# Seven-product scheduling of the early input projections: the combinations of pair 8 kept in unused blocks of the transposed input, new unit orders and fill counts, and the last convolution tap moved to ScalarE

A Trainium2 kernel in Tile, reviewed for correctness before it was run.

## The reference

~~~python
import math, functools
import jax, jax.numpy as jnp
from jax import lax
import numpy as np
D_MODEL = 4096
BATCH = 1
SEQ = 256
DEPTH = 1
CHUNK = 64
LEFT_CHUNKS = 8
BAND = LEFT_CHUNKS + 1
ATT_WIDTH = D_MODEL // 2
CONV_WIDTH = D_MODEL - ATT_WIDTH
N_HEADS = 16
HEAD_DIM = ATT_WIDTH // N_HEADS
MAX_REL = 256
CONV_K = 31
PLE_DIM = 256
EPS = 1e-6
NEG_INF = -1e30
IN_COLS = 4 * ATT_WIDTH + 3 * CONV_WIDTH
kernel_name = "hymba_chunked_attn_conformer_conv_block"
def rms_norm(x, g):
    xf = x.astype(jnp.float32)
    y = xf * lax.rsqrt(jnp.mean(xf * xf, axis=-1, keepdims=True) + EPS)
    return (y * g.astype(jnp.float32)).astype(x.dtype)
def layer_norm(x, g, b):
    xf = x.astype(jnp.float32)
    mu = jnp.mean(xf, axis=-1, keepdims=True)
    xc = xf - mu
    var = jnp.mean(xc * xc, axis=-1, keepdims=True)
    y = xc * lax.rsqrt(var + EPS) * g.astype(jnp.float32) + b.astype(jnp.float32)
    return y.astype(x.dtype)
def rel_bias(table):
    i = np.arange(CHUNK)[:, None, None]
    j = np.arange(BAND)[None, :, None]
    k = np.arange(CHUNK)[None, None, :]
    dist = (LEFT_CHUNKS - j) * CHUNK + i - k
    idx = np.clip(dist, -MAX_REL, MAX_REL) + MAX_REL
    return table[:, idx].astype(jnp.float32)
def chunked_attention(q, k, v, table):
    B, T, H, Dh = q.shape
    NC = T // CHUNK
    qc = (q * (Dh ** -0.5)).reshape(B, NC, CHUNK, H, Dh)
    pad = ((0, 0), (LEFT_CHUNKS * CHUNK, 0), (0, 0), (0, 0))
    kc = jnp.pad(k, pad).reshape(B, NC + LEFT_CHUNKS, CHUNK, H, Dh)
    vc = jnp.pad(v, pad).reshape(B, NC + LEFT_CHUNKS, CHUNK, H, Dh)
    s = jnp.stack(
        [jnp.einsum('bcqhd,bckhd->bhcqk', qc, kc[:, j:j + NC],
                    preferred_element_type=jnp.float32) for j in range(BAND)],
        axis=4)
    s = s + rel_bias(table)[None, :, None]
    valid = (np.arange(NC)[:, None] - LEFT_CHUNKS + np.arange(BAND)[None, :]) >= 0
    s = jnp.where(valid[None, None, :, None, :, None], s, NEG_INF)
    pr = jax.nn.softmax(s.reshape(B, H, NC, CHUNK, BAND * CHUNK), axis=-1)
    pr = pr.reshape(B, H, NC, CHUNK, BAND, CHUNK).astype(v.dtype)
    o = functools.reduce(
        lambda acc, t: acc + t,
        [jnp.einsum('bhcqk,bckhd->bcqhd', pr[:, :, :, :, j], vc[:, j:j + NC]) for j in range(BAND)])
    return o.reshape(B, T, H * Dh)
def conv_module(a, g, w_dw, b_dw, ln_g, ln_b, w_pw, b_pw):
    u = a * jax.nn.sigmoid(g)
    u = jnp.pad(u, ((0, 0), (CONV_K - 1, 0), (0, 0)))
    u = lax.conv_general_dilated(
        u, w_dw[:, None, :], window_strides=(1,), padding='VALID',
        dimension_numbers=('NWC', 'WIO', 'NWC'),
        feature_group_count=CONV_WIDTH) + b_dw
    u = jax.nn.silu(layer_norm(u, ln_g, ln_b))
    return u @ w_pw + b_pw
def setup_inputs(seed: int = 0) -> dict:
    key = jax.random.key(seed)
    ks = jax.random.split(key, 20)
    n = jax.random.normal
    f = jnp.float32
    return {
        "x": n(ks[0], (BATCH, SEQ, D_MODEL), f),
        "p": n(ks[1], (DEPTH, BATCH, SEQ, PLE_DIM), f),
        "norm_in_g": 1.0 + 0.05 * n(ks[2], (DEPTH, D_MODEL), f),
        "w_in": n(ks[3], (DEPTH, D_MODEL, IN_COLS), f) * D_MODEL ** -0.5,
        "rel_table": 0.1 * n(ks[4], (DEPTH, N_HEADS, 2 * MAX_REL + 1), f),
        "w_dw": n(ks[5], (DEPTH, CONV_K, CONV_WIDTH), f) * CONV_K ** -0.5,
        "b_dw": 0.02 * n(ks[6], (DEPTH, CONV_WIDTH), f),
        "conv_ln_g": 1.0 + 0.05 * n(ks[7], (DEPTH, CONV_WIDTH), f),
        "conv_ln_b": 0.02 * n(ks[8], (DEPTH, CONV_WIDTH), f),
        "w_pw": n(ks[9], (DEPTH, CONV_WIDTH, CONV_WIDTH), f) * CONV_WIDTH ** -0.5,
        "b_pw": 0.02 * n(ks[10], (DEPTH, CONV_WIDTH), f),
        "attn_out_g": 1.0 + 0.05 * n(ks[11], (DEPTH, ATT_WIDTH), f),
        "conv_out_g": 1.0 + 0.05 * n(ks[12], (DEPTH, CONV_WIDTH), f),
        "w_out": n(ks[13], (DEPTH, D_MODEL, D_MODEL), f) * D_MODEL ** -0.5,
        "ple_norm_g": 1.0 + 0.05 * n(ks[14], (DEPTH, D_MODEL), f),
        "w_ple_gate": n(ks[15], (DEPTH, D_MODEL, D_MODEL), f) * D_MODEL ** -0.5,
        "b_ple_gate": 0.02 * n(ks[16], (DEPTH, D_MODEL), f),
        "w_ple": n(ks[17], (DEPTH, PLE_DIM, D_MODEL), f) * PLE_DIM ** -0.5,
        "final_g": 1.0 + 0.05 * n(ks[18], (D_MODEL,), f),
    }
def reference(x, p, norm_in_g, w_in, rel_table, w_dw, b_dw, conv_ln_g, conv_ln_b,
              w_pw, b_pw, attn_out_g, conv_out_g, w_out, ple_norm_g, w_ple_gate,
              b_ple_gate, w_ple, final_g):
    B, T, _ = x.shape
    h = x
    for i in range(DEPTH):
        xn = rms_norm(h, norm_in_g[i])
        proj = xn @ w_in[i]
        q, k, v, z_a, a_c, g_c, z_c = jnp.split(
            proj, np.cumsum([ATT_WIDTH] * 4 + [CONV_WIDTH] * 2)[:6].tolist(), axis=-1)
        shp = (B, T, N_HEADS, HEAD_DIM)
        y_a = chunked_attention(q.reshape(shp), k.reshape(shp), v.reshape(shp), rel_table[i])
        y_a = rms_norm(y_a, attn_out_g[i]) * jax.nn.silu(z_a)
        y_c = conv_module(a_c, g_c, w_dw[i], b_dw[i], conv_ln_g[i], conv_ln_b[i], w_pw[i], b_pw[i])
        y_c = rms_norm(y_c, conv_out_g[i]) * jax.nn.silu(z_c)
        h = h + jnp.concatenate([y_a, y_c], axis=-1) @ w_out[i]
        gate = jax.nn.sigmoid(rms_norm(h, ple_norm_g[i]) @ w_ple_gate[i] + b_ple_gate[i])
        h = h + gate * (p[i] @ w_ple[i])
    return rms_norm(h, final_g)
_drawn_inputs = setup_inputs
def setup_inputs(seed=0):
    import zlib
    import numpy as np
    out = dict(_drawn_inputs(seed))
    spreads = {}
    factors = {'b_dw': 3.814,
     'conv_ln_g': 2.827,
     'conv_ln_b': 8.0,
     'b_pw': 5.087,
     'attn_out_g': 3.434,
     'conv_out_g': 3.451,
     'ple_norm_g': 27.21,
     'b_ple_gate': 64.0}
    for name, (base, spread) in spreads.items():
        noise = np.random.default_rng([zlib.crc32(name.encode()), seed]).standard_normal(out[name].shape)
        drawn = base * np.exp(spread * noise) if base else spread * noise
        out[name] = __import__('jax').numpy.asarray(drawn.astype(out[name].dtype))
    for name, factor in factors.items():
        out[name] = (out[name] * factor).astype(out[name].dtype)
    return out
~~~

## The kernel before

This version passed the check below.

Parts that the change does not touch are left out, as marked.

~~~python
from collections import deque
from contextlib import ExitStack, contextmanager
from functools import partial
import concourse.bass as bass
import concourse.tile as tile
from concourse import mybir
from concourse.masks import make_identity
from concourse._compat import with_exitstack
F32 = mybir.dt.float32
F32R = mybir.dt.float32r
AF = mybir.ActivationFunctionType
ALU = mybir.AluOpType
AX = mybir.AxisListType
P = 128
NB = 512
KC = 2
WARM = (5, 3, 2)
EPS = 1e-6
NEG = -1e30
@with_exitstack
def hybrid_block(
    ctx: ExitStack,
# ... lines 23 to 43 left out
):
    nc = tc.nc
    _, T, D = x.shape
    NH = T // P
    AW = attn_out_g.shape[1]
    CW = conv_out_g.shape[1]
    H = rel_table.shape[1]
    HD = AW // H
    TAPS = w_dw.shape[1]
    PAD = TAPS - 1
    PLE = p.shape[3]
    KD = D // P
    KCW = CW // P
    GH = NB // HD
    MAXR = (rel_table.shape[2] - 1) // 2
    assert HD == P and NH == 2
    sides = [tc.nc.default_side, bass.opposite_side(tc.nc.default_side)]
    def pool(name, bufs, stack=ctx, side=0, **kw):
        return stack.enter_context(tc.tile_pool(name=name, bufs=bufs, side=sides[side], **kw))
# ... lines 63 to 73 left out
    def tmp_psum():
        return ps_tmp.tile([P, 512], F32, tag="tmp", name="tmp_ps")
    pin = tc.keep_in_program_order
    gin_rows = spool.tile([KD, P], F32, tag="s", name="gin_rows")
# ... lines 78 to 81 left out
    x_first = act.tile([P, NH, NB], F32, tag="act", name="xin")
# ... lines 83 to 88 left out
    w_first = [wpool.tile([P, 2, NB], F32, tag="w", name="wt") for _ in range(2)]
# ... lines 90 to 96 left out
    idle = spool.tile([P, NB], mybir.dt.bfloat16, tag="pT", name="idle")
    nc.vector.memset(idle, 0.0)
    idle_out = cpool.tile([P, 1], F32, name="idle_out")
# ... lines 100 to 105 left out
    ident = cpool.tile([P, P], F32, name="ident")
    make_identity(nc, ident)
    mean_w = spool.tile([P, P], F32, name="mean_w", bufs=1)
    nc.gpsimd.memset(mean_w, 1.0 / CW)
    mhalf = cpool.tile([P, NH], F32, name="mhalf")
# ... lines 111 to 117 left out
    g_in = cpool.tile([P, KD], F32, name="g_in")
    pin(nc.vector.tensor_copy(g_in, gin_ps[:, :KD]))
    def big_tile(pool=None):
        return (pool or big).tile([P, 4, 2, T], F32R, tag="big", name="big_t")
    def split_from_psum(dst, i, src, scale):
        hi, lo = dst[:, i, 0, :], dst[:, i, 1, :]
        return (
# ... lines 125 to 129 left out
    last_transpose = []
    def transposed(src, blocks, then=lambda ins: None):
        pt = tmp_psum()
        for i, b in enumerate(blocks):
# ... lines 134 to 147 left out
    def weight_parts(w, col, k0, kc, tiles=None):
        wt = wpool.tile([P, KC, NB], F32, tag="w", name="wt")
# ... lines 150 to 154 left out
    def part_tiles():
        return [wpool.tile([P, KC, NB], F32R, tag=tag, name=tag, bufs=3) for tag in ("wh", "wl")]
    def parts_of(wt, kc, tiles=None):
        if tiles is None:
            tiles = part_tiles()
# ... lines 160 to 168 left out
    def high_and_minus(wt):
        wh = wpool.tile([P, KC, NB], F32R, tag="wh", name="wh", bufs=3)
        nc.scalar.copy(wh, wt)
        low = spool.tile([P, KC, NB], F32R, tag="stage", name="low")
# ... lines 173 to 176 left out
    def queued_behind(made):
        with ExitStack() as queued:
            for ins in made:
                queued.enter_context(tc.issue_after(ins.ins))
            yield
    def accumulate(acc, h, lhs, kb, wh, wl, k, kblocks, then=lambda ins: None):
        t, i = lhs[kb // 4], kb % 4
        xh = t[:, i, 0, h * P : (h + 1) * P]
# ... lines 185 to 193 left out
    def product(w, col, lhs, kblocks, pool=None, tag="acc", fills=2):
        acc = [
            (pool or ps_acc).tile([P, NB], F32, tag=tag, name=f"acc{h}") for h in range(NH)
        ]
        for k0 in range(0, kblocks, KC):
            kc = min(KC, kblocks - k0)
            wh, wl = weight_parts(w, col, k0, kc)
            for k in range(kc):
                for h in range(NH):
                    accumulate(acc[h], h, lhs, k0 + k, wh, wl, k, kblocks)
            fill(fills)
        return acc
    def sum_rows():
        return [spool.tile([P, NB], F32, tag="row", name="comb", bufs=3) for _ in range(2)]
    def combined_parts(dst, at, s, a, a01, a11, g, then=lambda ins: None, at_places=None):
        a00, a10 = a[:, :P], a[:, P:]
        s3, s5, s2, s4 = (s[:, i * P : (i + 1) * P] for i in range(4))
        stt = nc.vector.scalar_tensor_tensor
        then(nc.vector.tensor_tensor(s3, a00, a10, ALU.subtract))
        then(stt(s5, a11, g, a10, ALU.mult, ALU.subtract))
        then(stt(s2, s5, -1.0, a00, ALU.mult, ALU.subtract))
        then(stt(s4, a01, g, s2, ALU.mult, ALU.add))
        def split():
            if at_places:
                for i, (hi, lo) in enumerate(at_places):
                    src = s[:, i * P : (i + 1) * P]
                    nc.scalar.copy(hi, src)
                    nc.vector.tensor_tensor(lo, src, hi.bitcast(F32), ALU.subtract)
                return
            hi, lo = dst[:, at : at + 2, 0, :], dst[:, at : at + 2, 1, :]
            src = s.rearrange("q (i t) -> q i t", t=T)
            then(nc.scalar.copy(hi, src))
            then(nc.vector.tensor_tensor(lo, src, hi.bitcast(F32), ALU.subtract))
        return split
    def combine(dst, at, pts, g):
        a, s = sum_rows()
        nc.scalar.activation(a[:, :T], pts[0], AF.Identity, scale=g[:, :1])
        combined_parts(dst, at, s, a[:, :T], pts[1][:, :P], pts[1][:, P:], g[:, 1:2])()
    def combine_again(dst, at, t, i, rows, then=lambda ins: None, at_places=None):
        a, s = rows
        then(
            nc.vector.tensor_tensor(
# ... lines 236 to 239 left out
        return combined_parts(
            dst, at, s, a[:, :T], a[:, T : T + P], a[:, T + P :], 1.0, then, at_places
        )
    def comb_tile(combs, n_kept=0):
        if len(combs) < D // NB // 2 - 1 + n_kept:
            combs.append(big_tile(more))
        else:
            combs.append(keep.tile([P, 4, 2, T], F32R, tag="comb", name="comb_t"))
    def operand(src, g, c, tiles, combs, pool=None, combined=True):
        t = big_tile(pool)
        if c % 2 == 0:
            comb_tile(combs)
        for pair in range(2):
# ... lines 253 to 256 left out
            if pair == 0 and combined:
                combine(combs[c // 2], 2 * (c % 2), pts, g[:, :2])
        tiles.append(t)
    def pair_parts(src):
        tiles = [upool.tile([P, 2, NB], F32R, tag=tag, name=tag) for tag in ("uh", "ul")]
        return parts_of(src, 2, tiles)[0]
    def units(text):
        return [
            (int(u.rstrip("*+-")), "".join(f for f in "*+" if f in u), "-" in u)
            for u in text.split()
        ]
    dense = units("1 0* 3 2* 5 4* 6* 7 8* 9 10* 11 12* 14* 13 15")
    denser = units("1 0* 3 2* 5 4* 13* 7- 6*- 8* 10*- 9 12* 14* 11 15")
    first = units("0 1 3 5 7 9 11 13 15 2* 8 4* 10 6* 12 14")
    early = units("1 3 5 0+ 7 9 2+ 11 13 4+ 15 8 6+ 10 12 14")
    early_five = units("1 3 5 0+ 7 9 2+ 11 4* 13 6+ 15 8* 10 12 14")
    early_six = units("1 3 5 0+ 7 2* 9 4+ 11 6* 13 8+ 15 10* 12 14")
    early_seven = units("1 3 5 0+ 7 2* 9 4+ 11 6* 13 8+ 10* 15 12* 14")
    early_fills = (5, 6, 1, 5, 6, 1, 5, 6, 1, 5, 6, 1, 2, 5, 5, 4)
    six_fills = (6, 6, 1, 5, 1, 5, 1, 5, 1, 5, 1, 5, 1, 6, 7, 7)
    seven_fills = (6, 6, 1, 5, 1, 5, 1, 5, 1, 5, 1, 2, 5, 2, 5, 7)
    norm = units("1 3 5 7 9 11 0+ 13 2* 15 4+ 8 6* 10 12 14")
    norm_fills = (7, 8, 8, 8, 6, 4, 2, 3, 2, 3, 2, 2, 0, 6, 5, 5)
    final = units("1 0* 3 2* 5 4* 6* 7 8* 9 10* 12* 11 13 14 15")
    late = units("1 3 5 7 9 11 13 15 0* 2 4* 6 8* 10* 12 14")
    def spare_places(tiles):
        return [[t[:, 0, q, P:] for q in range(2)] for t in tiles]
    places = {}
    def combine_into_places(pair, tiles):
        rows = sum_rows()
        places[pair] = spare_places(tiles[:4])
        t, i = tiles[pair // 2], pair % 2 * 2
        combine_again(None, None, t, i, rows, at_places=places[pair])()
    def mixed_product(
        w, col, lhs, comb, order, on_helpers, ahead=None, fills=(0,), on_begin=None, apart=NB,
        left=(), begin=None, after_sevens=lambda: None,
    ):
        c = [[ps_acc.tile([P, NB], F32, tag="acc", name=f"acc{h}{j}") for j in range(2)] for h in range(NH)]
        helper = {}
        begun, ends = set(), {}
        n_left = len(left) // 2
        for n, (_, seven, _) in enumerate(order[: len(order) - n_left]):
            for name in ("P1", "P5", "P6", "P7", "P2", "P3", "P4") if seven else ("P2", "P3", "P4", "X"):
                ends[name] = n
        banks = {"P2": c[0][0], "P3": c[0][1], "P4": c[1][0], "X": c[1][1]}
        made, held = [], []
        def add_left(h, js, out=None, cols=slice(None)):
            for m in range(0, len(held), 2):
                for j in js:
                    dst = c[h][j] if out is None else out[:, cols]
                    for i, (kb, (wh, wl)) in enumerate(held[m : m + 2]):
                        xh, xl = block(kb, h)
                        for kind, (a, b) in enumerate(((xh, wh), (xl, wh), (xh, wl))):
# ... lines 310 to 315 left out
                            )
        def add(name, x, w2, n, final, kinds=range(3), then=lambda ins: None):
            for kind in kinds:
                a, b = ((x[0], w2[0]), (x[1], w2[0]), (x[0], w2[1]))[kind]
# ... lines 320 to 327 left out
        def block(kb, h):
            t = lhs[kb // 4]
            return [t[:, kb % 4, q, h * P : (h + 1) * P] for q in range(2)]
        def add_plain(n, k, wh, wl, **kw):
            pair = order[n][0]
            for j in range(2):
                for h in range(NH):
                    name = (("P2", "P3"), ("P4", "X"))[h][j]
                    add(name, block(2 * pair + k, h), (wh[:, j], wl[:, j]), n, k == 1, **kw)
        waiting = []
        def add_waiting(n):
            while waiting and waiting[0][0] <= n:
                waiting.pop(0)[1]()
        sums = {}
        def sums_ahead(n):
            for m in range(n, min(n + 3, len(order))):
                if order[m][1] != "+" or m in sums:
                    continue
                ua = sums[m] = upool.tile([P, 2, NB], F32, tag="u", name="ua")
                rows = w[2 * order[m][0] * P : (2 * order[m][0] + 1) * P, :]
                step = P * rows.ap[0][0]
                def columns(first, step):
                    return bass.AP(
                        tensor=rows.tensor, offset=rows.offset + first,
                        ap=[list(rows.ap[0]), [step, 2], [1, NB]],
                    )
                nc.sync.dma_start(ua, columns(col + apart, 0))
                nc.gpsimd.dma_start(ua, columns(col, step + apart), accum_op=ALU.add)
        done, after = 0, ExitStack()
        if begin:
            done, behind = begin(add_plain)
            for ins in behind:
                after.enter_context(tc.issue_after(ins.ins))
        last_seven = max((n for n, (_, seven, _) in enumerate(order) if seven), default=None)
        for n, (pair, seven, by_dma) in enumerate(order):
            if n < done:
# ... lines 364 to 367 left out
            for k in range(2):
                wt = wpool.tile([P, 2, NB], F32, tag="w", name="wt")
# ... lines 370 to 374 left out
            sums_ahead(n)
            if n >= len(order) - n_left:
                for k in range(2):
                    tiles = left[2 * (n - len(order) + n_left) + k]
# ... lines 379 to 396 left out
            if begins:
                for name in ("P1", "P5", "P7", "P6"):
                    helper[name] = ps_tmp.tile([P, NB], F32, tag="tmp", name=f"acc_{name}")
# ... lines 400 to 406 left out
            else:
                ua = ub = upool.tile([P, 2, NB], F32, tag="u", name="ua")
# ... lines 409 to 419 left out
            if seven == "*" and not sums:
                ub = upool.tile([P, 2, NB], F32, tag="u", name="ub")
# ... lines 422 to 425 left out
            def s_of(i):
                if pair in places:
                    return places[pair][i]
                t, at = comb[pair] if isinstance(comb, dict) else (comb[pair // 4], pair % 4)
                return [t[:, at + i // 2, q, (i % 2) * P : (i % 2 + 1) * P] for q in range(2)]
            k0, k1 = 2 * pair, 2 * pair + 1
# ... lines 432 to 444 left out
            if begins:
                tc.add_manual_dep(
# ... lines 447 to 450 left out
            if n == last_seven:
                on_helpers(helper)
                after_sevens()
            fill(fills[n % len(fills)])
        after.close()
        return (c, add_left) if left else c
    tt, stt = nc.vector.tensor_tensor, nc.vector.scalar_tensor_tensor
    QUARTERS = ((0, 0), (1, 0), (0, 1), (1, 1))
    def helper_sums(helper, z):
        nc.scalar.copy(z[1][0], helper["P1"])
        tt(z[1][0], helper["P6"], z[1][0], ALU.add)
        tt(z[0][1], helper["P5"], z[1][0], ALU.add)
        tt(z[1][0], helper["P7"], z[1][0], ALU.add)
        tt(z[1][1], helper["P5"], z[1][0], ALU.add)
    def sum_tiles(*homes):
        homes = homes or (dict(tag="stage"),) * 2
        t = [spool.tile([P, NH, NB], F32, name="z", **kw) for kw in homes]
        return t, [[t[j][:, h] for j in range(2)] for h in range(NH)]
    def scaled_pair(w, col, apart, order, r, fills, homes=(), **kw):
        t, z = [], []
        def on_helpers(helper):
            for dst, src in zip((t, z), sum_tiles(*homes)):
                dst.extend(src)
            nc.scalar.activation(z[0][0], helper["P1"], AF.Identity, scale=r[:, :1])
            helper_sums(helper, z)
            for h, j in QUARTERS[1:]:
                nc.scalar.activation(z[h][j], z[h][j], AF.Identity, scale=r[:, h : h + 1])
        c = mixed_product(w, col, xT, xS, order, on_helpers, fills=fills, apart=apart, **kw)
        for h, j in QUARTERS:
            stt(
                z[h][j], c[h][j], r[:, h : h + 1], z[h][j],
                ALU.mult, ALU.subtract if j else ALU.add,
            )
        return t
    def square_sum(dst, src, scale=1.0):
        junk = spool.tile([P, NB], mybir.dt.bfloat16, tag="junk", name="junk", bufs=1)
        to = junk.rearrange("q (g d) -> q g d", d=src.shape[2]) if len(src.shape) == 3 else junk[:, : src.shape[1]]
        return nc.scalar.activation(to, src, AF.Square, scale=scale, accum_out=dst)
    def rstd_of(partial, n, name):
        r = cpool.tile([P, partial.shape[1]], F32, name=name)
# ... lines 491 to 493 left out
    ssq_x = cpool.tile([P, NH, D // NB], F32, name="ssq_x")
    xT = []
    xS = {}
    for c in range(0, 4, 2):
        if c:
            t = upool.tile([P, 4, 2, T], F32R, tag="big", name="big_t", bufs=1)
        else:
            t = keep.tile([P, 4, 2, T], F32R, tag="comb", name="comb_t")
        xS.update({2 * c: (t, 0), 2 * c + 2: (t, 2)})
    r_x = cpool.tile([P, NH], F32, name="r_x")
    def combinations(c, then=lambda ins: None):
        rest = []
        def begin():
            rows = spool.tile([P, 2, NB], F32, tag="stage", name="comb")
            rest.append(
                combine_again(*xS[2 * c], xT[c], 0, (rows[:, 0], rows[:, 1]), then)
            )
        return begin, lambda: rest.pop()()
    def first_pairs(add):
        xin, weights, made = [x_first], [w_first], {}
        n_x = D // NB
        def load(n):
            weights.append([])
            for k in range(2):
                t = wpool.tile([P, 2, NB], F32, tag="w", name="wt")
                pin(nc.sync.dma_start(t, two_columns(w_in0, 2 * first[n][0] + k, o_a, o_g - o_a)))
                weights[n].append(t)
            if n < n_x:
                t = act.tile([P, NH, NB], F32, tag="act", name="xin")
                src = x[0, :, n * NB : (n + 1) * NB].rearrange("(h q) n -> q h n", q=P)
                pin(nc.sync.dma_start(t, src))
                xin.append(t)
        def parts(n, k):
            made[n, k], both = parts_of(weights[n][k], 2)
# ... lines 528 to 534 left out
        def operands(c, *banks):
            pts = [zip(blocks, transposed(xin[c], blocks, then=pin)) for blocks in banks]
            for b, pt in (one for turn in zip(*pts) for one in turn):
                both = split_from_psum(xT[c], b, pt, g_in[:, 4 * c + b : 4 * c + b + 1])
                last[:] = [*(pin(i) for i in both), *last_transpose]
        def products(n, k, *kinds):
# ... lines 541 to 543 left out
        sums = deque(part for c in range(1, 4) for part in combinations(c, pin))
        xT.append(big_tile())
        load(1)
        for k in range(2):
# ... lines 548 to 563 left out
        for n in range(1, n_x + 1):
# ... lines 565 to 573 left out
            if n == n_x:
                parameters(pin)
            if n > 2:
                sums.popleft()()
            products(n, 0, *split)
            if n < n_x:
                xT.append(big_tile())
                operands(n, (0, 1), (2, 3))
                parts(n + 1, 1)
            if n == n_x - 1:
                behind[:] = last
            products(n, 1, *split)
        nc.vector.tensor_reduce(r_x, ssq_x, AX.X, ALU.add)
        rsqrt(r_x, r_x, D)
        later.extend(combinations(0))
        return n_x + 1, behind
    rows = [(conv_ln_g, KCW), (conv_ln_b, KCW), (b_dw, KCW), (attn_out_g, AW // P),
            (conv_out_g, KCW), (ple_norm_g, KD)]
    n_rows = sum(n for _, n in rows)
    at = [sum(n for _, n in rows[:i]) for i in range(len(rows))]
    prm_rows = spool.tile([n_rows, P], F32, tag="s", name="prm_rows")
    DWC = 4
    DWR = TAPS * KCW // DWC
    dw_rows = spool.tile([DWR, DWC, P], F32, tag="hd", name="dw_rows", bufs=5)
    taps = w_dw[0].rearrange("t (b j q) -> (t b) j q", j=DWC, q=P)
    parameter_loads = [
        (prm_rows[r0 : r0 + n, :], src[0].rearrange("(k q) -> k q", q=P))
        for (src, n), r0 in zip(rows, at)
    ] + [
        (dw_rows[lo:hi], taps[lo:hi])
        for lo, hi in ((0, DWR // 32 * 32), (DWR // 32 * 32, DWR))
    ]
    prm = cpool.tile([P, n_rows], F32, name="prm")
    ln_g, ln_b, bdw, ga, gc, gp = (prm[:, a : a + n] for a, (_, n) in zip(at, rows))
    dw = spool.tile([P, KCW, TAPS], F32, name="dw", bufs=1)
    def parameters(then):
# ... lines 610 to 614 left out
            last_transpose[:] = [
                nc.tensor.transpose(
                    dps[:, j * DWR : (j + 1) * DWR], dw_rows[:, j, :], ident[:DWR, :DWR]
                )
            ]
            then(*last_transpose)
        then(
            nc.vector.tensor_copy(
                dw.rearrange("q (b j) t -> q j t b", j=DWC),
                dps[:, : DWC * DWR].rearrange("q (j t b) -> q j t b", j=DWC, t=TAPS),
            )
        )
    conv = []
    def conv_tap(cv, uT, i, b, k):
        if k == PAD:
            nc.vector.tensor_scalar(
                cv[:, i, :], uT[:, i, :], dw[:, b, k : k + 1], bdw[:, b : b + 1], ALU.mult, ALU.add
            )
        else:
            nc.vector.scalar_tensor_tensor(
                cv[:, i, PAD - k :], uT[:, i, : T + k - PAD], dw[:, b, k : k + 1],
                cv[:, i, PAD - k :], ALU.mult, ALU.add,
            )
    def comb_place(where, tag, **kw):
        return where.tile([P, 2, 2, T], F32R, tag=tag, name="comb_x", **kw), 0
    def more_combinations(pair):
        if pair in (7, 9, 11):
            c = (pair + 1) // 2
            xS[2 * c] = comb_place(act, "act") if c < 6 else comb_place(spool, "hd", bufs=5)
            later.extendleft(reversed(combinations(c)))
    def glu_conv(c):
        if c == 0:
            sg, gate = scaled_pair(
                w_in0, o_a, o_g - o_a, first, r_x, (1,), begin=first_pairs
            )
        else:
            sg, gate = scaled_pair(
                w_in0, o_a + c * NB, o_g - o_a,
                *((early, r_x, early_fills) if c == 1 else (early_seven, r_x, seven_fills)),
                ahead=more_combinations if c == 2 else None,
            )
        for h in range(NH):
            nc.scalar.activation(gate[:, h, :], gate[:, h, :], AF.Sigmoid)
            tt(sg[:, h, :], sg[:, h, :], gate[:, h, :], ALU.mult)
        uT = spool.tile([P, 4, T], F32, tag="hd", name="uT", bufs=5)
        for pair in range(2):
            pt = tmp_psum()
            for i in range(2):
                for h in range(NH):
                    b = 2 * pair + i
                    nc.tensor.transpose(
                        pt[:, i * T + h * P : i * T + (h + 1) * P],
                        sg[:, h, b * P : (b + 1) * P],
                        ident,
                    )
            nc.scalar.copy(
                uT[:, 2 * pair : 2 * pair + 2, :], pt.rearrange("q (i t) -> q i t", t=T)
            )
        cv = act.tile([P, 4, T], F32, tag="act", name="cv")
        for i in range(4):
            for k in reversed(range(TAPS)):
                later.append(partial(conv_tap, cv, uT, i, 4 * c + i, k))
        conv.append(cv)
    uS = []
    def layer_norm_swish():
# ... lines 680 to 685 left out
        def stat(key, m, scale=1.0):
            st[key] = cpool.tile([P, T], F32, tag="ln_stat", name=key)
            nc.scalar.activation(st[key], m, AF.Identity, scale=scale)
        def mean(s):
            m = tmp_psum()
# ... lines 691 to 698 left out
        def center(c, i):
            cv = conv[c]
            nc.vector.tensor_tensor(cv[:, i, :], cv[:, i, :], st["mu"], ALU.subtract)
        def square(c):
            s = hd_tile("sq")
# ... lines 704 to 708 left out
        def variance(s):
# ... lines 710 to 716 left out
            st["r"] = cpool.tile([P, NH], F32, name="r_ln")
            rsqrt(st["r"], m[:, :NH], 1)
        def spread(s):
            m = tmp_psum()
            for h in range(NH):
                d = s[:, 0, h * P : (h + 1) * P]
                nc.vector.tensor_scalar(d, ident, st["r"][:, h : h + 1], None, ALU.mult)
                nc.tensor.matmul(m[:, h * P : (h + 1) * P], mean_w, d, start=True, stop=True)
            stat("rs", m[:, :T], float(CW))
        def swish(c, i):
            cv, b = conv[c], 4 * c + i
            nc.vector.tensor_tensor(cv[:, i, :], cv[:, i, :], st["rs"], ALU.mult)
            nc.scalar.activation(
                cv[:, i, :], cv[:, i, :], AF.Silu,
                scale=ln_g[:, b : b + 1], bias=ln_b[:, b : b + 1],
            )
        def split(c, i):
# ... lines 734 to 736 left out
            hi, lo = uS[c][:, i, 0, :], uS[c][:, i, 1, :]
            nc.scalar.copy(hi, conv[c][:, i, :])
            nc.vector.tensor_tensor(lo, conv[c][:, i, :], hi.bitcast(F32), ALU.subtract)
        n = len(conv)
        rest = [lambda: None] * 4
        later.extend(partial(total, c) for c in range(n))
        later.append(lambda: mean(st["s"]))
# ... lines 744 to 756 left out
    ssq_a = cpool.tile([P, NH, AW // NB], F32, name="ssq_a")
    def to_heads(st, t):
        for pair in range(GH // 2):
            pt = tmp_psum()
            for i in range(2):
                for h in range(NH):
# ... lines 763 to 767 left out
                    )
            nc.scalar.copy(
                t[:, 2 * pair : 2 * pair + 2, :], pt.rearrange("q (i t) -> q i t", t=T)
            )
        return t
    def attention(g):
        qT, kT, v, bias = qs[g], ks.pop(g), vs.pop(g), biases.pop(g)
        y = qT.rearrange("q g (h d) -> q h g d", h=NH)
        for hd in range(GH):
            sp = tmp_psum()
            nc.tensor.matmul(sp[:, :P], qT[:, hd, :P], kT[:, hd, :P], start=True, stop=True)
            nc.tensor.matmul(sp[:, P : P + T], qT[:, hd, P:], kT[:, hd, :], start=True, stop=True)
            s = spool.tile([P, P + T], F32, tag="s", name="s")
            nm = spool.tile([P, NH], F32, tag="nm", name="nm")
            den = spool.tile([P, NH], F32, tag="den", name="den")
            for h, (lo, hi) in enumerate(((0, P), (P, P + T))):
                n = hi - lo
                nc.vector.scalar_tensor_tensor(
                    s[:, lo:hi], sp[:, lo:hi], HD ** -0.5, bias[:, hd, n - 1 :: -1],
                    ALU.mult, ALU.add,
                )
                nc.vector.tensor_reduce(nm[:, h : h + 1], s[:, lo:hi], AX.X, ALU.max, negate=True)
                nc.scalar.activation(
                    s[:, lo:hi], s[:, lo:hi], AF.Exp, bias=nm[:, h : h + 1],
                    accum_out=den[:, h : h + 1],
                )
# ... lines 794 to 797 left out
            pT = spool.tile([P, 3 * P], F32, tag="pT", name="pT")
            nc.scalar.copy(pT, pt[:, : 3 * P])
            o = tmp_psum()
            vc = slice(hd * HD, (hd + 1) * HD)
            nc.tensor.matmul(o[:, :HD], pT[:, :P], v[:, 0, vc], start=True, stop=True)
            nc.tensor.matmul(o[:, HD : 2 * HD], pT[:, P : 2 * P], v[:, 0, vc], start=True, stop=False)
            nc.tensor.matmul(o[:, HD : 2 * HD], pT[:, 2 * P :], v[:, 1, vc], start=False, stop=True)
            for h in range(NH):
                nc.scalar.activation(
                    y[:, h, hd], o[:, h * HD : (h + 1) * HD], AF.Identity, scale=den[:, h : h + 1]
                )
        for h in range(NH):
# ... lines 810 to 812 left out
    def hd_tile(name):
        return spool.tile([P, GH, T], F32, tag="hd", name=name, bufs=5)
    def load_bias(g):
        bias = biases[g] = hd_tile("bias")
        span = 2 * MAXR + 1
        nc.sync.dma_start(
            bias,
            bass.AP(
                tensor=rel_table.tensor,
# ... lines 822 to 824 left out
        )
        nc.gpsimd.memset(bias[: P // 2, :, : P // 2], NEG)
    home = dict(tag="hd", bufs=5)
    def queries_of(g, st):
        qs[g] = act.tile([P, GH, T], F32, tag="act", name="qT")
        to_heads(st, qs[g])
    def keys_of(g, st):
        ks[g] = hd_tile("kT")
        to_heads(st, ks[g])
    def heads(*parts, order=None, fills=early_fills, **kw):
        cols = [o + g * NB for o, g in parts]
        tiles = scaled_pair(
            w_in0, cols[0], cols[1] - cols[0], order or early, r_x, fills,
            homes=[home if o == o_v else dict(tag="stage") for o, _ in parts], **kw
        )
        for (o, g), t in zip(parts, tiles):
            if o == o_v:
                vs[g] = t
            else:
                (queries_of if o == o_q else keys_of)(g, t)
    def open_late():
        nonlocal more
        first_sums.close()
        more = pool("more", 4)
    n_g = H // GH
    assert n_g == CW // NB == 4
    glu_conv(0)
    glu_conv(1)
    load_bias(0)
    heads((o_q, 0), (o_k, 0))
    heads((o_v, 0), (o_v, 1))
    attention(0)
    glu_conv(2)
    load_bias(1)
    heads((o_q, 1), (o_k, 1))
    attention(1)
    glu_conv(3)
    moved = comb_place(spool, "hd", bufs=5)
    nc.scalar.copy(moved[0], xS[10][0])
    xS[10] = moved
    load_bias(2)
    heads((o_q, 2), (o_k, 2))
    heads((o_q, 3), (o_v, 2), order=early_six, fills=six_fills)
    attention(2)
    layer_norm_swish()
    load_bias(3)
    heads((o_k, 3), (o_v, 3), order=norm, fills=norm_fills, after_sevens=open_late)
    attention(3)
    r_a = rstd_of(ssq_a, AW, "r_a")
    def broadcast_row(src, n0, n, **kw):
        kw = kw or dict(tag="row", bufs=3)
        t = spool.tile([P, n], F32, name="row", **kw)
        nc.sync.dma_start(
            t, bass.AP(tensor=src.tensor, offset=src.offset + n0, ap=[[0, P], [1, n]])
        )
        return t
    fill(len(later))
    point = units("1 3 4 5 0* 6 2* 7"), units("0 1 2 3 4 5 6 7")
    uC = {}
    for c in range(2):
        uC[2 * c] = act.tile([P, 2, 2, T], F32R, tag="act", name="comb_u"), 0
        scratch = spool.tile([P, 2, NB], F32, tag="stage", name="comb")
        combine_again(*uC[2 * c], uS[c], 0, (scratch[:, 0], scratch[:, 1]))()
    first_scratch.close()
    spool = upool = pool("lpool", 2, side=1)
    y_c = []
    ssq_c = cpool.tile([P, NH, CW // NB], F32, name="ssq_c")
    for c0, order in zip(range(0, CW // NB, 2), point):
        row = broadcast_row(b_pw, c0 * NB, 2 * NB, tag="stage")
        rows = [row[:, j * NB : (j + 1) * NB] for j in range(2)]
        ys, z = [], []
        def y_tiles():
            ys.extend(act.tile([P, NH, NB], F32, tag="act", name="y_c") for _ in range(2))
        def on_helpers(helper):
            y_tiles()
            z.extend([ys[j][:, h, :] for j in range(2)] for h in range(NH))
            tt(z[0][0], helper["P1"], rows[0], ALU.add)
            helper_sums(helper, z)
            for h, j in QUARTERS[1:]:
                tt(z[h][j], z[h][j], rows[j], ALU.subtract if j else ALU.add)
        acc = mixed_product(w_pw[0], c0 * NB, uS, uC, order, on_helpers)
        if not z:
            y_tiles()
        for h, j in QUARTERS:
            y = ys[j][:, h, :]
            if z:
                tt(y, acc[h][j], y, ALU.subtract if j else ALU.add)
            else:
                tt(y, acc[h][j], rows[j], ALU.add)
            square_sum(ssq_c[:, h, c0 + j : c0 + j + 1], y)
        y_c.extend(ys)
    nc.scalar.activation(idle_out, ssq_c[:, 0, 1:2], AF.Silu)
    r_c = rstd_of(ssq_c, CW, "r_c")
    xS = [xS[0][0]]
    for c in range(2, D // NB):
        if c % 2 == 0:
            comb_tile(xS, 1)
        combine_again(xS[c // 2], 2 * (c % 2), xT[c], 0, sum_rows())()
    combine_into_places(13, xT)
    def gated(ys, c0, col, r_y, order, ahead):
        z = []
        def on_helpers(helper):
            z.extend(sum_tiles()[1])
            nc.scalar.copy(z[0][0], helper["P1"])
            helper_sums(helper, z)
        acc = mixed_product(w_in0, col + c0 * NB, xT, xS, order, on_helpers, ahead=ahead, fills=(2,))
        for h, j in QUARTERS:
            zz, y = z[h][j], ys[c0 + j][:, h]
            tt(zz, acc[h][j], zz, ALU.subtract if j else ALU.add)
            nc.scalar.activation(zz, zz, AF.Silu, scale=r_x[:, h : h + 1])
            if len(y.shape) == 3:
                zz = zz.rearrange("q (g d) -> q g d", d=HD)
            later.append(partial(stt, y, y, r_y[:, h : h + 1], zz, ALU.mult, ALU.mult))
    def before_last(make):
        return lambda pair: make(0) if pair == dense[-1][0] else None
    yT, yS = [], []
    def y_ahead(pair):
        while len(yT) < min(pair // 2 + 2, D // NB):
            c = len(yT)
            if c == D // NB - 2:
                fill(len(later))
            y, g, at = (y_a[c], ga, 4 * c) if c < len(y_a) else (y_c[c - len(y_a)], gc, 4 * (c - len(y_a)))
            operand(
                y, g[:, at : at + 4], c, yT, yS, None if c else more, combined=c < D // NB - 1
            )
        if pair == late[9][0]:
            rest = []
            later.append(
                lambda: rest.append(combine_again(yS[-1], 2, yT[-1], 0, sum_rows()))
            )
            later.append(lambda: rest.pop()())
    for ys, o_z, r_y in ((y_a, o_za, r_a), (y_c, o_zc, r_c)):
        for c0 in range(0, len(ys), 2):
# ... lines 958 to 964 left out
    def embedding():
        pin = spool.tile([P, NH, PLE], F32, tag="row", name="pin", bufs=3)
# ... lines 967 to 976 left out
    ssq_h = cpool.tile([P, NH, D // NB], F32, name="ssq_h")
    for c0 in range(0, D // NB, 2):
        for j in range(2):
            hc = act.tile([P, NH, NB], F32, tag="act", name="hc")
# ... lines 981 to 993 left out
        acc = mixed_product(
            w_out[0], c0 * NB, yT, yS, denser if c0 else late, on_helpers,
            ahead=y_ahead if c0 == 0 else before_last(h_ahead) if c0 + 2 == D // NB else None,
            fills=(2,),
        )
        for h, j in QUARTERS:
            hc = hs[c0 + j][:, h, :]
            tt(hc, acc[h][j], hc, ALU.add)
            later.append(partial(square_sum, ssq_h[:, h, c0 + j : c0 + j + 1], hc))
        if c0 == 0:
            combine_into_places(13, yT)
    fill(len(later))
    r_h = rstd_of(ssq_h, D, "r_h")
    n_f = D // NB
    ssq_f = cpool.tile([P, NH, n_f + 2], F32, name="ssq_f")
    nc.vector.memset(ssq_f[:, :, :1], EPS)
    square_f = partial(square_sum, scale=D ** -0.5)
    def gated_pair(c0, order, ahead):
        z, rows, fgs = [], [], []
        def on_begin():
# ... lines 1014 to 1069 left out
    for j in range(2):
        wt = wpool.tile([P, 2, NB], F32, tag="w", name="wt")
# ... lines 1072 to 1075 left out
    def embedded(h, j):
        pacc = ps_tmp.tile([P, NB], F32, tag="tmp", name="pacc")
# ... lines 1078 to 1091 left out
    end = cpool.tile([P, 2, NH], F32, name="end")
# ... lines 1093 to 1128 left out
    for i, cols in enumerate(halves):
        part = ps_acc.tile([P, NB], F32, tag="acc", name="part")
# ... lines 1131 to 1143 left out
_INS = ['x', 'p', 'norm_in_g', 'w_in', 'rel_table', 'w_dw', 'b_dw', 'conv_ln_g', 'conv_ln_b',
        'w_pw', 'b_pw', 'attn_out_g', 'conv_out_g', 'w_out', 'ple_norm_g', 'w_ple_gate',
        'b_ple_gate', 'w_ple', 'final_g']
_OUTS = [((1, 256, 4096), 'float32')]
def kernel(**inputs):
# ... lines 1149 to 1155 left out
    for name in _INS:
        a = _np.ascontiguousarray(inputs[name])
        arrays[f"in_{name}_dram"] = a
        args.append(nc.dram_tensor(f"in_{name}_dram", a.shape, _mybir.dt.from_np(a.dtype), kind="ExternalInput").ap())
    for i, (shape, dtype) in enumerate(_OUTS):
        dt = _mybir.dt.from_np(_np.dtype(dtype))
        args.append(nc.dram_tensor(f"out_{i}_dram", shape, dt, kind="ExternalOutput").ap())
# ... lines 1163 to 1168 left out
~~~

## The change

The change lets more of the early projections use the seven-product scheme. The four combinations of pair 8 are built during the first product, `glu_conv(0)`, and kept in the `h = 1` halves of block 0 of `xT[0..3]`, which the seven-product form of pairs 0, 2, 4 and 6 never reads. Pair 8 then needs no tile of its own, so `glu_conv(1)` and the first two `heads` calls can run five seven-product pairs, and the copy of `xS[10]` into an "hd" slot goes away. The tap at `k == PAD` moves to ScalarE to relieve VectorE, and the fill counts are re-balanced.

~~~diff
--- before.py
+++ after.py
@@ -268,26 +268,31 @@
     dense = units("1 0* 3 2* 5 4* 6* 7 8* 9 10* 11 12* 14* 13 15")
     denser = units("1 0* 3 2* 5 4* 13* 7- 6*- 8* 10*- 9 12* 14* 11 15")
     first = units("0 1 3 5 7 9 11 13 15 2* 8 4* 10 6* 12 14")
     early = units("1 3 5 0+ 7 9 2+ 11 13 4+ 15 8 6+ 10 12 14")
-    early_five = units("1 3 5 0+ 7 9 2+ 11 4* 13 6+ 15 8* 10 12 14")
+    early_five = units("1 3 5 0+ 7 9 2+ 11 8* 13 4+ 15 10 6+ 12 14")
     early_six = units("1 3 5 0+ 7 2* 9 4+ 11 6* 13 8+ 15 10* 12 14")
     early_seven = units("1 3 5 0+ 7 2* 9 4+ 11 6* 13 8+ 10* 15 12* 14")
+    third_seven = units("1 3 5 0+ 7 2* 9 4+ 11 6* 13- 8+ 10*- 15 12* 14")
+    five_fills = (5, 6, 1, 4, 5, 1, 4, 1, 4, 1, 4, 5, 1, 2, 4, 4)
     early_fills = (5, 6, 1, 5, 6, 1, 5, 6, 1, 5, 6, 1, 2, 5, 5, 4)
     six_fills = (6, 6, 1, 5, 1, 5, 1, 5, 1, 5, 1, 5, 1, 6, 7, 7)
+    third_fills = (7, 7, 7, 4, 8, 4, 8, 4, 7, 4, 7, 4, 4, 7, 4, 8)
     seven_fills = (6, 6, 1, 5, 1, 5, 1, 5, 1, 5, 1, 2, 5, 2, 5, 7)
     norm = units("1 3 5 7 9 11 0+ 13 2* 15 4+ 8 6* 10 12 14")
     norm_fills = (7, 8, 8, 8, 6, 4, 2, 3, 2, 3, 2, 2, 0, 6, 5, 5)
     final = units("1 0* 3 2* 5 4* 6* 7 8* 9 10* 12* 11 13 14 15")
     late = units("1 3 5 7 9 11 13 15 0* 2 4* 6 8* 10* 12 14")
     def spare_places(tiles):
         return [[t[:, 0, q, P:] for q in range(2)] for t in tiles]
     places = {}
+    def combination_in_places(pair, tiles, rows):
+        places[pair] = spare_places(tiles[:4])
+        t, i = tiles[pair // 2], pair % 2 * 2
+        return combine_again(None, None, t, i, rows, at_places=places[pair])
     def combine_into_places(pair, tiles):
         rows = sum_rows()
-        places[pair] = spare_places(tiles[:4])
-        t, i = tiles[pair // 2], pair % 2 * 2
-        combine_again(None, None, t, i, rows, at_places=places[pair])()
+        combination_in_places(pair, tiles, rows)()
     def mixed_product(
         w, col, lhs, comb, order, on_helpers, ahead=None, fills=(0,), on_begin=None, apart=NB,
         left=(), begin=None, after_sevens=lambda: None,
     ):
@@ -508,8 +513,14 @@
             rest.append(
                 combine_again(*xS[2 * c], xT[c], 0, (rows[:, 0], rows[:, 1]), then)
             )
         return begin, lambda: rest.pop()()
+    def early_places():
+        rest = []
+        def begin():
+            rows = spool.tile([P, 2, NB], F32, tag="stage", name="comb")
+            rest.append(combination_in_places(8, xT, (rows[:, 0], rows[:, 1])))
+        return begin, lambda: rest.pop()()
     def first_pairs(add):
         xin, weights, made = [x_first], [w_first], {}
         n_x = D // NB
         def load(n):
@@ -585,8 +596,9 @@
             products(n, 1, *split)
         nc.vector.tensor_reduce(r_x, ssq_x, AX.X, ALU.add)
         rsqrt(r_x, r_x, D)
         later.extend(combinations(0))
+        later.extend(early_places())
         return n_x + 1, behind
     rows = [(conv_ln_g, KCW), (conv_ln_b, KCW), (b_dw, KCW), (attn_out_g, AW // P),
             (conv_out_g, KCW), (ple_norm_g, KD)]
     n_rows = sum(n for _, n in rows)
@@ -626,32 +638,37 @@
         )
     conv = []
     def conv_tap(cv, uT, i, b, k):
         if k == PAD:
-            nc.vector.tensor_scalar(
-                cv[:, i, :], uT[:, i, :], dw[:, b, k : k + 1], bdw[:, b : b + 1], ALU.mult, ALU.add
+            nc.scalar.activation(
+                cv[:, i, :], uT[:, i, :], AF.Identity,
+                scale=dw[:, b, k : k + 1], bias=bdw[:, b : b + 1],
             )
         else:
             nc.vector.scalar_tensor_tensor(
                 cv[:, i, PAD - k :], uT[:, i, : T + k - PAD], dw[:, b, k : k + 1],
                 cv[:, i, PAD - k :], ALU.mult, ALU.add,
             )
-    def comb_place(where, tag, **kw):
-        return where.tile([P, 2, 2, T], F32R, tag=tag, name="comb_x", **kw), 0
+    def comb_place(where, tag):
+        return where.tile([P, 2, 2, T], F32R, tag=tag, name="comb_x"), 0
     def more_combinations(pair):
-        if pair in (7, 9, 11):
+        if pair in (9, 11):
             c = (pair + 1) // 2
-            xS[2 * c] = comb_place(act, "act") if c < 6 else comb_place(spool, "hd", bufs=5)
+            xS[2 * c] = comb_place(act, "act")
             later.extendleft(reversed(combinations(c)))
+    early_groups = (
+        (early_five, r_x, five_fills), (third_seven, r_x, third_fills),
+        (early_seven, r_x, seven_fills),
+    )
     def glu_conv(c):
         if c == 0:
             sg, gate = scaled_pair(
                 w_in0, o_a, o_g - o_a, first, r_x, (1,), begin=first_pairs
             )
         else:
             sg, gate = scaled_pair(
                 w_in0, o_a + c * NB, o_g - o_a,
-                *((early, r_x, early_fills) if c == 1 else (early_seven, r_x, seven_fills)),
+                *(early_groups[c - 1]),
                 ahead=more_combinations if c == 2 else None,
             )
         for h in range(NH):
             nc.scalar.activation(gate[:, h, :], gate[:, h, :], AF.Sigmoid)
@@ -850,19 +867,16 @@
     assert n_g == CW // NB == 4
     glu_conv(0)
     glu_conv(1)
     load_bias(0)
-    heads((o_q, 0), (o_k, 0))
-    heads((o_v, 0), (o_v, 1))
+    heads((o_q, 0), (o_k, 0), order=early_five, fills=five_fills)
+    heads((o_v, 0), (o_v, 1), order=early_five, fills=five_fills)
     attention(0)
     glu_conv(2)
     load_bias(1)
     heads((o_q, 1), (o_k, 1))
     attention(1)
     glu_conv(3)
-    moved = comb_place(spool, "hd", bufs=5)
-    nc.scalar.copy(moved[0], xS[10][0])
-    xS[10] = moved
     load_bias(2)
     heads((o_q, 2), (o_k, 2))
     heads((o_q, 3), (o_v, 2), order=early_six, fills=six_fills)
     attention(2)
@@ -914,8 +928,9 @@
             square_sum(ssq_c[:, h, c0 + j : c0 + j + 1], y)
         y_c.extend(ys)
     nc.scalar.activation(idle_out, ssq_c[:, 0, 1:2], AF.Silu)
     r_c = rstd_of(ssq_c, CW, "r_c")
+    places.pop(8)
     xS = [xS[0][0]]
     for c in range(2, D // NB):
         if c % 2 == 0:
             comb_tile(xS, 1)
~~~

## The check

The check is the build for the chip, then a run in the instruction-level simulator with its race detector on. The run must end, and the outputs must be finite and agree with the reference within bounds. The ways it can end:

A. it passes
B. a data race: two accesses to the same memory (SBUF, PSUM or DRAM) that nothing orders, a PSUM bank conflict among them
C. a semaphore race: a wait that different increments can meet, or an increment or clear that is not ordered with a wait and can change what the wait sees
D. deadlock or hang: instructions wait on each other for ever, whether the build finds the cycle, the simulator stops, or the run times out
E. NaN or inf turns up in an output or on the way
F. wrong values: finite, but they differ from the reference by more than the check allows
G. a read of memory that was never written or still holds another tile's data, or an access out of bounds
H. the build refuses the kernel: no space, an operand or instruction that the hardware rules do not allow, or a check of the builder such as low-precision accumulation
I. the chip stops the program with an error

## The review, before the run

**Storage of pair 8 (highest risk).** `spare_places(tiles[:4])` yields `t[:, 0, q, P:]` for `xT[0..3]`. That is block 4c for rows 128..255, the a10 operand of pair 2c, so the a10 of pairs 0, 2, 4 and 6. `combination_in_places(8, xT, ...)` overwrites them with s3, s5, s2 and s4 of pair 8. From then on nothing may read those four blocks as x.

Readers after the write, in program order:
- Rest of `first` (`2* 8 4* 10 6* 12 14`): pair 0 ran plain at n = 0, and 2, 4 and 6 are seven-product. Safe.
- `combinations(1..3)` finish inside `first_pairs`: six parts, popped for n = 3..8. `combinations(0)` sits ahead of `early_places()` in `later`. Safe.
- `early`, `early_five`, `early_six`, `early_seven`, `third_seven`, `norm`: 0, 2, 4 and 6 all carry `*` or `+`. Safe.
- `more_combinations` reads `xT[5]` and `xT[6]`. Safe.
- After `places.pop(8)`, `for c in range(2, D // NB)` runs `combine_again(xS[c // 2], 2 * (c % 2), xT[c], 0, sum_rows())()`. For c = 2 and 3 this rebuilds pairs 4 and 6 from blocks 0 and 1 of `xT[2]` and `xT[3]`. `combined_parts` takes `a00, a10 = a[:, :P], a[:, P:]`, so a10 comes from exactly the overwritten halves. **Not safe.**

`places.pop(8)` only forgets the Python entry; nothing puts x back. `xS = [xS[0][0]]` keeps only the tile of pairs 0 and 2; the old tile of pairs 4 and 6 is not carried over. In the old version the first write to these places was `combine_into_places(13, xT)`, which comes after this loop.

**Size of the error.** The seven-product identity holds for whatever a10 it is given. Rows 0..127 therefore stay right, while rows 128..255 get s2 of pair 8 in place of K block 8 and s4 in place of K block 12. With unit-variance x, s2 has variance about 3 and s4 about 4. The error variance is about (1+3+1+4)/32 = 0.28, a standard deviation near 0.53 on a z of about 1. This enters every `gated` product that runs pairs 4 and 6 by seven, as `denser` does (`4*` and `6*-`), for both z_a and z_c. It passes through Silu, is scaled by gains near 3.4 and goes through `w_out`. No reasonable bound absorbs that, and every value stays finite.

**Ordering.** All accesses to `xT` are tile accesses, so Tile orders the overwrite and the later read. The read is ordered and initialised; it simply sees the wrong contents. No race and no NaN follow.

**Slots.**
- "act": the two extra tiles were xS[8] and xS[10] and are now xS[10] and xS[12]. xS[12] is last read in `glu_conv(3)`. The count stays at cv0..3, two or three queries and the x combinations, about 8 as before.
- "hd": the worst moment is `heads((o_v, 0), (o_v, 1))`. `five_fills` sums to 52, so 20 taps of uT0 remain at entry and 42 are drained before n = 13. That leaves uT1, bias, kT, v0 and v1, which is 5.
- "stage": `early_places` needs two fills after the two of `combinations(0)`. If `later` is otherwise empty, the fills of 1 end it at n = 12, before `on_helpers` at n = 13.

**Availability.** xS[10] and xS[12] are queued at pairs 9 and 11 with `extendleft`, ahead of `10*-` and `12*`. No remaining early order reads `xS[8]`; `s_of` looks in `places` first.

**Conv tap.** ACTIVATE computes `func(scale * in + bias)` with per-partition operands (the Trainium skill, "ScalarE: Activation LUTs"), so Identity matches the old multiply-add.

**Lesser doubt.** `13-` and `10*-` bring the by-DMA path into the early phase; its code is partly hidden, but `denser` already uses it.

The place that deserves the least trust is the rebuild of pairs 4 and 6 from `xT[2]` and `xT[3]`.

A 4%, B 1%, C 1%, D 3%, E 1%, F 86%, G 1%, H 3%, I 0%

Forecast: F

## The result

The version gave wrong values.

~~~text
output 0 (1, 256, 4096): relative error 3.377e-01 (under 2e-2 is asked for); farthest at (0, 138, 2109): -0.12138684093952179 for -2.7735867500305176
~~~

## The repair

A later version passed the same check. Against the failing version:

~~~diff
--- before.py
+++ after.py
@@ -266,38 +266,36 @@
             for u in text.split()
         ]
     dense = units("1 0* 3 2* 5 4* 6* 7 8* 9 10* 11 12* 14* 13 15")
     denser = units("1 0* 3 2* 5 4* 13* 7- 6*- 8* 10*- 9 12* 14* 11 15")
     first = units("0 1 3 5 7 9 11 13 15 2* 8 4* 10 6* 12 14")
     early = units("1 3 5 0+ 7 9 2+ 11 13 4+ 15 8 6+ 10 12 14")
     early_five = units("1 3 5 0+ 7 9 2+ 11 8* 13 4+ 15 10 6+ 12 14")
     early_six = units("1 3 5 0+ 7 2* 9 4+ 11 6* 13 8+ 15 10* 12 14")
     early_seven = units("1 3 5 0+ 7 2* 9 4+ 11 6* 13 8+ 10* 15 12* 14")
-    third_seven = units("1 3 5 0+ 7 2* 9 4+ 11 6* 13- 8+ 10*- 15 12* 14")
-    five_fills = (5, 6, 1, 4, 5, 1, 4, 1, 4, 1, 4, 5, 1, 2, 4, 4)
+    five_fills = (5, 6, 1, 4, 6, 1, 5, 1, 5, 1, 4, 6, 1, 2, 5, 5)
+    third_fills = (6, 6, 4, 5, 5, 4, 5, 4, 5, 4, 5, 4, 5, 4, 6, 6)
     early_fills = (5, 6, 1, 5, 6, 1, 5, 6, 1, 5, 6, 1, 2, 5, 5, 4)
     six_fills = (6, 6, 1, 5, 1, 5, 1, 5, 1, 5, 1, 5, 1, 6, 7, 7)
-    third_fills = (7, 7, 7, 4, 8, 4, 8, 4, 7, 4, 7, 4, 4, 7, 4, 8)
-    seven_fills = (6, 6, 1, 5, 1, 5, 1, 5, 1, 5, 1, 2, 5, 2, 5, 7)
+    seven_fills = (6, 6, 1, 5, 1, 5, 1, 5, 3, 5, 1, 2, 5, 2, 5, 7)
     norm = units("1 3 5 7 9 11 0+ 13 2* 15 4+ 8 6* 10 12 14")
     norm_fills = (7, 8, 8, 8, 6, 4, 2, 3, 2, 3, 2, 2, 0, 6, 5, 5)
     final = units("1 0* 3 2* 5 4* 6* 7 8* 9 10* 12* 11 13 14 15")
     late = units("1 3 5 7 9 11 13 15 0* 2 4* 6 8* 10* 12 14")
     def spare_places(tiles):
         return [[t[:, 0, q, P:] for q in range(2)] for t in tiles]
     places = {}
-    def combination_in_places(pair, tiles, rows):
-        places[pair] = spare_places(tiles[:4])
+    def combination_in_places(pair, tiles, rows, homes):
+        places[pair] = homes
         t, i = tiles[pair // 2], pair % 2 * 2
-        return combine_again(None, None, t, i, rows, at_places=places[pair])
+        return combine_again(None, None, t, i, rows, at_places=homes)
     def combine_into_places(pair, tiles):
-        rows = sum_rows()
-        combination_in_places(pair, tiles, rows)()
+        combination_in_places(pair, tiles, sum_rows(), spare_places(tiles[:4]))()
     def mixed_product(
         w, col, lhs, comb, order, on_helpers, ahead=None, fills=(0,), on_begin=None, apart=NB,
         left=(), begin=None, after_sevens=lambda: None,
     ):
         c = [[ps_acc.tile([P, NB], F32, tag="acc", name=f"acc{h}{j}") for j in range(2)] for h in range(NH)]
         helper = {}
         begun, ends = set(), {}
         n_left = len(left) // 2
         for n, (_, seven, _) in enumerate(order[: len(order) - n_left]):
@@ -512,19 +510,21 @@
             rows = spool.tile([P, 2, NB], F32, tag="stage", name="comb")
             rest.append(
                 combine_again(*xS[2 * c], xT[c], 0, (rows[:, 0], rows[:, 1]), then)
             )
         return begin, lambda: rest.pop()()
     def early_places():
         rest = []
         def begin():
             rows = spool.tile([P, 2, NB], F32, tag="stage", name="comb")
-            rest.append(combination_in_places(8, xT, (rows[:, 0], rows[:, 1])))
+            two = spool.tile([P, 2, 2, P], F32R, name="comb_p", bufs=1)
+            homes = spare_places(xT[:2]) + [[two[:, i, q] for q in range(2)] for i in range(2)]
+            rest.append(combination_in_places(8, xT, (rows[:, 0], rows[:, 1]), homes))
         return begin, lambda: rest.pop()()
     def first_pairs(add):
         xin, weights, made = [x_first], [w_first], {}
         n_x = D // NB
         def load(n):
             weights.append([])
             for k in range(2):
                 t = wpool.tile([P, 2, NB], F32, tag="w", name="wt")
                 pin(nc.sync.dma_start(t, two_columns(w_in0, 2 * first[n][0] + k, o_a, o_g - o_a)))
@@ -644,37 +644,38 @@
                 scale=dw[:, b, k : k + 1], bias=bdw[:, b : b + 1],
             )
         else:
             nc.vector.scalar_tensor_tensor(
                 cv[:, i, PAD - k :], uT[:, i, : T + k - PAD], dw[:, b, k : k + 1],
                 cv[:, i, PAD - k :], ALU.mult, ALU.add,
             )
     def comb_place(where, tag):
         return where.tile([P, 2, 2, T], F32R, tag=tag, name="comb_x"), 0
-    def more_combinations(pair):
-        if pair in (9, 11):
-            c = (pair + 1) // 2
-            xS[2 * c] = comb_place(act, "act")
-            later.extendleft(reversed(combinations(c)))
-    early_groups = (
-        (early_five, r_x, five_fills), (third_seven, r_x, third_fills),
-        (early_seven, r_x, seven_fills),
-    )
+    def more_combinations(at, new):
+        def ahead(pair):
+            if pair == at:
+                xS[new] = comb_place(act, "act")
+                later.extendleft(reversed(combinations(new // 2)))
+        return ahead
+    early_groups = {
+        1: (early_five, r_x, five_fills, None),
+        2: (early_six, r_x, third_fills, more_combinations(9, 10)),
+        3: (early_seven, r_x, seven_fills, more_combinations(11, 12)),
+    }
     def glu_conv(c):
         if c == 0:
             sg, gate = scaled_pair(
                 w_in0, o_a, o_g - o_a, first, r_x, (1,), begin=first_pairs
             )
         else:
             sg, gate = scaled_pair(
                 w_in0, o_a + c * NB, o_g - o_a,
-                *(early_groups[c - 1]),
-                ahead=more_combinations if c == 2 else None,
+                *early_groups[c][:3], ahead=early_groups[c][3],
             )
         for h in range(NH):
             nc.scalar.activation(gate[:, h, :], gate[:, h, :], AF.Sigmoid)
             tt(sg[:, h, :], sg[:, h, :], gate[:, h, :], ALU.mult)
         uT = spool.tile([P, 4, T], F32, tag="hd", name="uT", bufs=5)
         for pair in range(2):
             pt = tmp_psum()
             for i in range(2):
                 for h in range(NH):
~~~

## Which parts matter

Each of these was run through the same check:

- only the part of the repair at lines 670 to 671 (from `*(early_groups[c - 1]),`) of the failing version: was refused by the build ("IndexError: tuple index out of range /   line 1178, in kernel: hybrid_block(tc, *args) /   line 868, in hybrid_block: glu_conv(1)")
- the repair without its part at lines 275 to 280 (from `third_seven = units("1 3 5 0+ 7 2* 9 4+ 11 6* 13- 8+ 10*- 15 12* 14")`) of the failing version: passed the check

## Why

**The fault.** The change builds pair 8's combinations early through `rest.append(combination_in_places(8, xT, (rows[:, 0], rows[:, 1])))`. Inside, `places[pair] = spare_places(tiles[:4])` picks `t[:, 0, q, P:]` of `xT[0]` to `xT[3]`. Each place is the half for rows 128..255 of one K block of x: blocks 0, 4, 8 and 12, which are the a10 operands of pairs 0, 2, 4 and 6.

The early orders tolerate this. After the write, pairs 0, 2, 4 and 6 run only in seven-product form, which takes a10 through combinations built earlier.

Later code does not tolerate it. After `places.pop(8)` and `xS = [xS[0][0]]`, only the tile with the combinations of pairs 0 and 2 is kept. The loop `for c in range(2, D // NB):` then calls `combine_again(xS[c // 2], 2 * (c % 2), xT[c], 0, sum_rows())()`, which reads blocks 0 and 1 of `xT[c]`. For c = 2 and c = 3 it rebuilds pairs 4 and 6, and `a00, a10 = a[:, :P], a[:, P:]` now takes pair 8's s2 from `xT[2]` and s4 from `xT[3]` in place of x. `places.pop(8)` drops the dictionary entry and restores nothing.

In the version before, the first write over x in these halves was `combine_into_places(13, xT)`, after this loop.

**How the message comes about.** The combinations for pairs 4 and 6 are consistent with a false a10, so the output rows that use a10, 128..255, go wrong in the z_a and z_c products. The estimated error of z there has a standard deviation near 0.53, on values whose own standard deviation is about 1. It passes through Silu, large gains and `w_out`. Every value stays finite. The reported farthest element is in row 138, inside that half, and a relative error of 3.377e-01 is of a plausible size.

**The repair.** The line that matches the fault is `homes = spare_places(xT[:2]) + [[two[:, i, q] for q in range(2)] for i in range(2)]`. The combinations s2 and s4 go to the new tile `comb_p`, so `xT[2]` and `xT[3]` keep x until pairs 4 and 6 are rebuilt. The halves in `xT[0]` and `xT[1]` are still overwritten. That is harmless in the code shown, because the combinations of pairs 0 and 2 survive in `xS[0][0]`, the loop starts at c = 2, and no order printed for `xT` takes pair 0 or 2 plainly after the write. Passing `homes` into `combination_in_places` only carries this through. This removes the cause; it does not hide it from the check.

**What the runs decide.** The repair without its part at lines 275 to 280 passed. The new fill counts and the removal of the `third_seven` definition are therefore not needed for the check to pass. The part at lines 670 to 671 alone was refused with an `IndexError`, since the failing version's `early_groups` holds tuples of three. It depends on the part that redefines `early_groups`, and that run says nothing about the fault.

**What is not settled.** No run changes only `homes`. The repair also makes `glu_conv(2)` use `early_six` and builds `xS[12]` in `glu_conv(3)`. That this regrouping has nothing to do with the wrong values is a reading of the code, in which the by-DMA path of `third_seven` is partly hidden, and not the result of a run. Whether the new tile fits beside the old schedule is also open. The smallest cure the evidence supports is the change of `homes` with its parameter, not run on its own.

## On a chip

Yes, a chip would compute the same wrong values and raise no error, because the overwrite and the later read are ordered accesses to initialised bytes that simply hold the wrong contents. This rests on the kernel's code; no chip run is shown.

## The review in hindsight

The review was right. The deciding step was to list every reader of the four overwritten halves in program order, past the early phase, until it reached `combine_again(xS[c // 2], 2 * (c % 2), xT[c], 0, sum_rows())()`. There it observed that "`places.pop(8)` only forgets the Python entry; nothing puts x back", and that `xS = [xS[0][0]]` keeps only pairs 0 and 2.

It also sized the error and said that rows 128..255 would be hit; the reported row 138 agrees. Its separation of ordering from contents is what led away from the race and stale-read letters.

Its "Lesser doubt" about `13-` and `10*-` in the early phase was not tested on its own. The repair stops using `third_seven`, so no run shows whether those by-DMA units were sound there.

## What to carry to other kernels

When a change parks new data in a part of a live tile that seems to have no readers left, follow every later reader of that tile to the end of the kernel, not just to the end of the phase being tuned. Look above all for code that rebuilds a derived value from the source, since it reads parts that the fast path skips. Dropping the bookkeeping entry for borrowed space does not restore what was there. Automatic ordering of tile accesses gives no protection, because the read is ordered and initialised and only the contents are wrong.
